# A change to a kernel

A Trainium2 kernel in Tile. Each change is traced through the code before it is run; then its result is given, and at the end why.

## The inputs

From the reference program:

~~~python
D_MODEL = 1024
BATCH = 1
SEQ = 512
DEPTH = 1
SC_WIDTH = D_MODEL // 4
SC_GROUPS = 4
SC_KERNEL = 3
SB_HEAD_DIM = 64
SB_HEADS = (D_MODEL // 4) // SB_HEAD_DIM
SB_WIDTH = SB_HEADS * SB_HEAD_DIM
SB_BLOCK = 128
SSM_INNER = D_MODEL // 2
SSM_HEAD_DIM = 64
SSM_HEADS = SSM_INNER // SSM_HEAD_DIM
SSM_GROUPS = 2
SSM_STATE = 64
SSM_CONV = 4
SSM_CHUNK = 256
SSM_CONV_DIM = SSM_INNER + 2 * SSM_GROUPS * SSM_STATE
N_BRANCH = 3
FFN_HIDDEN = -(-8 * D_MODEL // (3 * 256)) * 256
NORM_EPS = 1e-6
N_MOD = 6
PROJ_SIZES = (SC_WIDTH, SC_WIDTH, SC_WIDTH,
              SB_WIDTH, SB_WIDTH, SB_WIDTH,
              SSM_INNER, SSM_CONV_DIM, SSM_HEADS,
              D_MODEL, D_MODEL, D_MODEL)
IN_PROJ = sum(PROJ_SIZES)
kernel_name = "hybrid_shortconv_stickbreak_ssd_block"
_drawn_inputs = setup_inputs
def setup_inputs(seed: int = 0) -> dict:
    key = jax.random.key(seed)
    ks = jax.random.split(key, 24)
    f32 = jnp.float32
    def nrm(k, shape, fan_in):
        return jax.random.normal(k, shape, f32) * (fan_in ** -0.5)
    def gain(k, shape):
        return 1.0 + 0.05 * jax.random.normal(k, shape, f32)
    dt0 = jnp.exp(jax.random.uniform(ks[14], (DEPTH, SSM_HEADS), f32,
                                     jnp.log(1e-3), jnp.log(1e-1)))
    return {
        "x": jax.random.normal(ks[0], (BATCH, SEQ, D_MODEL), f32),
        "c": jax.random.normal(ks[1], (BATCH, D_MODEL), f32),
        "mod_w": nrm(ks[2], (DEPTH, D_MODEL, N_MOD * D_MODEL), D_MODEL),
        "mod_b": 0.02 * jax.random.normal(ks[3], (DEPTH, N_MOD * D_MODEL), f32),
        "g_pre_mix": gain(ks[4], (DEPTH, D_MODEL)),
        "g_post_mix": gain(ks[5], (DEPTH, D_MODEL)),
        "g_pre_ffn": gain(ks[6], (DEPTH, D_MODEL)),
        "g_post_ffn": gain(ks[7], (DEPTH, D_MODEL)),
        "w_in": nrm(ks[8], (DEPTH, D_MODEL, IN_PROJ), D_MODEL),
        "sc_conv_w": nrm(ks[9], (DEPTH, SC_KERNEL, SC_WIDTH), SC_KERNEL),
        "ssm_conv_w": nrm(ks[10], (DEPTH, SSM_CONV, SSM_CONV_DIM), SSM_CONV),
        "ssm_conv_b": 0.02 * jax.random.normal(ks[11], (DEPTH, SSM_CONV_DIM), f32),
        "ssm_dt_bias": dt0 + jnp.log(-jnp.expm1(-dt0)),
        "ssm_a_log": jnp.log(jax.random.uniform(ks[12], (DEPTH, SSM_HEADS), f32, 1.0, 16.0)),
        "ssm_d": 1.0 + 0.1 * jax.random.normal(ks[13], (DEPTH, SSM_HEADS), f32),
        "ssm_norm_w": gain(ks[15], (DEPTH, SSM_INNER)),
        "w_sc_out": nrm(ks[16], (DEPTH, SC_WIDTH, D_MODEL), SC_WIDTH),
        "w_sb_out": nrm(ks[17], (DEPTH, SB_WIDTH, D_MODEL), SB_WIDTH),
        "w_ssm_out": nrm(ks[18], (DEPTH, SSM_INNER, D_MODEL), SSM_INNER),
        "w_o": nrm(ks[19], (DEPTH, D_MODEL, D_MODEL), D_MODEL),
        "w_ffn_in": nrm(ks[20], (DEPTH, D_MODEL, 2 * FFN_HIDDEN), D_MODEL),
        "w_ffn_out": nrm(ks[21], (DEPTH, FFN_HIDDEN, D_MODEL), FFN_HIDDEN),
    }
def setup_inputs(seed=0):
    import zlib
    import numpy as np
    out = dict(_drawn_inputs(seed))
    spreads = {}
    factors = {'ssm_conv_b': 8.0, 'ssm_d': 8.0, 'ssm_norm_w': 5.535}
    for name, (base, spread) in spreads.items():
        noise = np.random.default_rng([zlib.crc32(name.encode()), seed]).standard_normal(out[name].shape)
        drawn = base * np.exp(spread * noise) if base else spread * noise
        out[name] = __import__('jax').numpy.asarray(drawn.astype(out[name].dtype))
    for name, factor in factors.items():
        out[name] = (out[name] * factor).astype(out[name].dtype)
    return out
~~~

## The kernel

This version passes the check below. Parts that the changes do not touch are left out, as marked.

~~~python
from contextlib import ExitStack, nullcontext
import concourse.bass as bass
import concourse.tile as tile
from concourse import mybir
from concourse._compat import with_exitstack
F32 = mybir.dt.float32
FR = mybir.dt.float32r
AF = mybir.ActivationFunctionType
ALU = mybir.AluOpType
PSUM = bass.MemoryType.PSUM
P = 128
T = 512
NTB = T // P
D = 1024
KD = D // P
FFN = 2816
MF = FFN // P
EPS = 1e-6
NT2 = 41
LOOK = 3
LATE = 3
C_SCB, C_SCC, C_SCX = 0, 256, 512
C_Q, C_K, C_V = 768, 1024, 1280
C_Z, C_XBC, C_DT = 1536, 2048, 2816
C_GATE = (2824, 3848, 4872)
@with_exitstack
def hybrid_block(ctx: ExitStack, tc, x, c, mod_w, mod_b, g_pre_mix, g_post_mix, g_pre_ffn,
# ... lines 28 to 31 left out
    vec, act, pool, pe = nc.vector, nc.scalar, nc.gpsimd, nc.tensor
    x, out = x[0], out[0]
    mod_w, mod_b, w_in = mod_w[0], mod_b[0], w_in[0]
    w_o, w_ffn_in, w_ffn_out = w_o[0], w_ffn_in[0], w_ffn_out[0]
    w_sc_out, w_sb_out, w_ssm_out = w_sc_out[0], w_sb_out[0], w_ssm_out[0]
    cp = ctx.enter_context(tc.tile_pool(name="cp", bufs=1))
    wp = ctx.enter_context(tc.tile_pool(name="wp", bufs=4))
    sm = ctx.enter_context(tc.tile_pool(name="sm", bufs=2))
    gp = ctx.enter_context(tc.tile_pool(name="gp", bufs=1))
    ps = ctx.enter_context(tc.tile_pool(name="ps", bufs=8, space=PSUM))
    def bank(name):
        return ps.tile([P, 512], F32, tag="bank", name=name)
    def half(hf):
        return slice(hf * 512, hf * 512 + 512)
    def blk(tb):
        return slice(tb * P, (tb + 1) * P)
    act.preload_act_table_set("natural_log_exp_and_others")
    hh = gp.tile([P, KD, T], FR, tag="h_hi", name="hh")
    hl = gp.tile([P, KD, T], FR, tag="h_lo", name="hl")
    ma = ExitStack()
    tp = ma.enter_context(tc.tile_pool(name="tp", bufs=1))
    def t2(name, dt=F32):
        return tp.tile([P, 512], dt, tag="t2", name=name, bufs=NT2)
    c8 = cp.tile([P, KD], F32, name="c8")
    nc.scalar.dma_start(c8, c[0].rearrange("(p r) -> p r", r=KD))
    def raw_tile():
        return wp.tile([P, 2048], F32, tag="wraw", name="wraw", bufs=3)
    def load_start(k):
        mwt = raw_tile().rearrange("p (r j n) -> p r j n", r=KD, j=2)
        for j in range(2):
            nc.sync.dma_start(
                mwt[:, :, j, :],
                mod_w[:, j * D + k * P:j * D + (k + 1) * P].rearrange("(p r) n -> p r n", r=KD))
        return mwt
    NX = 5
    XM = (4, 5, 0, 1, 2)
    def load_wx(k):
        wr = [t2("wxr")[:, 0:256], t2("wxr")[:, 0:384]]
        nc.sync.dma_start(wr[0], w_in[blk(k), C_XBC + 512:C_XBC + 768])
        nc.sync.dma_start(wr[1], w_in[blk(k), C_XBC:C_XBC + 384])
        return wr
    mws = {0: load_start(0)}
    xn = [[t2("xn") for _ in range(2)] for _ in range(NTB)]
    wrs = {}
    for tb in range(NTB):
        for hf in range(2):
            nc.sync.dma_start(xn[tb][hf], x[blk(tb), half(hf)])
        if tb == 1:
            wrs[0] = load_wx(0)
# ... lines 81 to 84 left out
    rows = cp.tile([P, P], F32, name="rows")
    R_GMIX, R_MODB, R_SC, R_SSM, R_CB, R_NW = 0, 8, 32, 38, 62, 68
    early = ((R_GMIX, g_pre_mix), (R_MODB, mod_b[0:2 * D].unsqueeze(0)))
    late = ((R_SC, sc_conv_w[0]), (R_SSM, ssm_conv_w[0]), (R_CB, ssm_conv_b),
            (R_NW, ssm_norm_w))
    def load_rows(eng, parts):
        for r0, src in parts:
            s2 = src.rearrange("a (r q) -> (a r) q", q=P)
            r0 = r0 + 32 if r0 >= 32 else r0
            eng.dma_start(rows[r0:r0 + s2.shape[0], :], s2)
    load_rows(nc.scalar, early)
    eps_c = cp.tile([P, 1], F32, name="eps_c")
    pool.memset(eps_c, EPS)
    one_c = cp.tile([P, 1], F32, name="one_c")
    pool.memset(one_c, 1.0)
    ident = cp.tile([P, P], F32, name="ident")
# ... lines 101 to 103 left out
    ones = cp.tile([P, P], F32, name="ones")
    pool.memset(ones, 1.0)
    onesr = cp.tile([P, P], FR, name="onesr")
    pool.memset(onesr.bitcast(F32), 1.0)
    dtb = cp.tile([P, 8], F32, name="dtb")
    aneg = cp.tile([P, 8], F32, name="aneg")
    dsk = cp.tile([P, 8], F32, name="dsk")
    def load_late():
        load_rows(nc.gpsimd, late)
        nc.gpsimd.dma_start(dtb, ssm_dt_bias[0].partition_broadcast(P))
        nc.gpsimd.dma_start(aneg, ssm_a_log[0].partition_broadcast(P))
        nc.gpsimd.dma_start(dsk, ssm_d[0].partition_broadcast(P))
    def rstd_from(dst, ssum, n):
        act.activation(dst, ssum, AF.Ln, scale=1.0 / n, bias=eps_c)
        act.activation(dst, dst, AF.Exp, scale=-0.5)
    def split(hi, lo, src):
        act.copy(hi, src)
        vec.tensor_tensor(lo, src, hi.bitcast(F32), ALU.subtract)
    def mm3(o, whi, wlo, xhi, xlo, start, stop):
        pe.matmul(o, whi, xhi, start=start, stop=False)
        pe.matmul(o, whi, xlo, start=False, stop=False)
        pe.matmul(o, wlo, xhi, start=False, stop=stop)
    def sigm(dst, src):
        act.activation(dst, src, AF.Exp, scale=-1.0)
        act.activation(dst, dst, AF.Ln, bias=one_c)
        act.activation(dst, dst, AF.Exp, scale=-1.0)
    chunks, pieces, raws = [], [], []
    at = {"dma": 0, "split": 0, "use": 0, "raw": 0}
    def w_cols(src, c0, n=256):
        chunks.append(("cols", [[(0, KD, src[:, c0:c0 + n])]], n, n // P))
    def w_rows(src, k0, nk, fs, ncol):
        chunks.append(("rows", [[(0, nk, src[k0 * P:(k0 + nk) * P, fs])]], ncol,
                       nk * ncol // 1024))
    def load_chunk():
        kind, groups, ncol, npc = chunks[at["dma"]]
        at["dma"] += 1
        got = []
        for parts in groups:
            raw = raw_tile()[:, 0:KD * 256 if kind != "cols" else KD * ncol]
            raw = raw.rearrange("p (k n) -> p k n", n=ncol)
            for k0, nk, src in parts:
                pat = "(p k) n -> p k n" if kind == "mod" else "(k p) n -> p k n"
                nc.sync.dma_start(raw[:, k0:k0 + nk, :], src.rearrange(pat, k=nk))
            got.append(raw)
        if kind == "mod":
            raws.append(got[0])
        for j in range(npc):
            for raw in got:
                pieces.append((kind, raw, ncol, j))
    def split_piece():
        while at["split"] >= len(pieces):
            load_chunk()
        kind, raw, ncol, j = pieces[at["split"]]
        n = {"cols": P, "v": 264, "rows": ncol}[kind]
        nk = {"cols": KD, "v": 2, "rows": 1024 // n}[kind]
        hi = wp.tile([P, 1024], FR, tag="whi", name="whi")[:, 0:nk * n]
        lo = wp.tile([P, 1024], FR, tag="wlo", name="wlo")[:, 0:nk * n]
        hi = hi.rearrange("p (k n) -> p k n", n=n)
        lo = lo.rearrange("p (k n) -> p k n", n=n)
        ks = slice(j * nk, (j + 1) * nk)
        if kind == "cols":
            split(hi, lo, raw[:, :, blk(j)])
        else:
            split(hi[:, :, 0:ncol], lo[:, :, 0:ncol], raw[:, ks, :])
        if kind == "v":
            split(hi[:, :, 256:264], lo[:, :, 256:264], wdr[:, ks, :])
        pieces[at["split"]] = (hi, lo)
        at["split"] += 1
    def piece():
        i = at["use"]
        at["use"] += 1
        while at["split"] < min(i + LOOK, n_pieces):
            with tc.high_priority() if at["split"] < 5 else nullcontext():
                split_piece()
        return pieces[i]
    def mod_chunk():
        i = at["raw"]
        at["raw"] += 1
        while len(raws) <= i:
            load_chunk()
        return raws[i]
    def mod_acc(acc, mw):
        vec.tensor_scalar(acc, mw[:, 0], sc8[:, 0:1], None, op0=ALU.mult)
        for r in range(1, KD):
            vec.scalar_tensor_tensor(acc, mw[:, r], sc8[:, r:r + 1], acc, op0=ALU.mult,
                                     op1=ALU.add)
    V = cp.tile([P, 72], F32, name="V")
    b1p = cp.tile([P, KD], F32, name="b1p")
    sc8 = cp.tile([P, KD], F32, name="sc8")
    ss = sm.tile([P, NTB, 2], F32, name="ss1", bufs=1)
    rs = sm.tile([P, NTB], F32, name="rs1", bufs=1)
    px = {}
    def start_pre(k):
        mw2 = mws.pop(k).rearrange("p r j n -> p r (j n)")
        acc = t2("smacc").rearrange("p (a n) -> p a n", a=2)
        for r in range(2):
            act.activation(acc[:, r, :], mw2[:, r], AF.Copy, scale=sc8[:, r:r + 1])
        return mw2, acc
    def start_mod(k, pre=None):
        mw2, acc = pre or start_pre(k)
        for r in range(2, KD):
            vec.scalar_tensor_tensor(acc[:, r % 2, :], mw2[:, r], sc8[:, r:r + 1],
                                     acc[:, r % 2, :], op0=ALU.mult, op1=ALU.add)
        out_ = sm.tile([P, 256], F32, tag="macc", name="macc")
        vec.tensor_tensor(out_, acc[:, 0, :], acc[:, 1, :], ALU.add)
        return out_
    def start_col(k, acc):
        pm = bank("pm")
        for j in range(2):
            pe.matmul(pm[:, j:j + 1], acc[:, blk(j)], ones[:, 0:1], start=True, stop=True)
        col = sm.tile([P, 2], F32, tag="mcol", name="mcol")
        vec.tensor_scalar(col[:, 0:1], pm[:, 0:1], V[:, R_MODB + k:R_MODB + k + 1], None,
                          op0=ALU.add)
        vec.tensor_scalar(col[:, 1:2], pm[:, 1:2], b1p[:, k:k + 1],
                          V[:, R_GMIX + k:R_GMIX + k + 1], op0=ALU.add, op1=ALU.mult)
        return col
    def start_tr(k, pt, tb):
        pe.transpose(pt[:, blk(tb)], xn[tb][k // 4][:, blk(k % 4)], ident)
    def start_hi(k, pt, col, h32, ts):
        act.activation(hh[:, k, ts], pt[:, ts], AF.Identity, scale=col[:, 1:2], bias=col[:, 0:1])
        act.activation(h32[:, ts], pt[:, ts], AF.Identity, scale=col[:, 1:2], bias=col[:, 0:1])
    def start_lo(k, h32, ts):
        vec.tensor_tensor(hl[:, k, ts], h32[:, ts], hh[:, k, ts].bitcast(F32), ALU.subtract)
    def start_w(k):
        wr = wrs.pop(k)
        wh = wp.tile([P, NX * P], FR, tag="whi", name="wxh")
        wl = wp.tile([P, NX * P], FR, tag="wlo", name="wxl")
        for r_, cs in zip(wr, (slice(0, 256), slice(256, 640))):
            act.copy(wh[:, cs], r_)
            pool.tensor_tensor(wl[:, cs], r_, wh[:, cs].bitcast(F32), ALU.subtract)
        return wh, wl
    def start_mm(k, i, part, ts):
        wh, wl = w
        lhs = (wh, wh, wl)[part]
        rhs = (hh, hl, hh)[part]
        pe.matmul(px[XM[i]][:, ts], lhs[:, blk(i)], rhs[:, k, ts],
                  start=(k == 0 and part == 0 and ts.start == 0),
                  stop=(k == KD - 1 and part == 2), skip_group_check=True)
    def squares(tb, eng2):
        act.activation(t2("sqx"), xn[tb][0], AF.Square, accum_out=ss[:, tb, 0:1])
        if eng2 is act:
            act.activation(t2("sqx"), xn[tb][1], AF.Square, accum_out=ss[:, tb, 1:2])
        else:
            vec.scalar_tensor_tensor(t2("sqx"), xn[tb][1], 1.0, xn[tb][1], op0=ALU.mult,
                                     op1=ALU.mult, accum_out=ss[:, tb, 1:2])
    def x_scale(t0):
        tr = slice(t0, t0 + 2)
        vec.tensor_tensor(rs[:, tr], ss[:, tr, 0], ss[:, tr, 1], ALU.add)
        rstd_from(rs[:, tr], rs[:, tr], D)
        for tb in (t0, t0 + 1):
            vec.tensor_scalar(xn[tb][0], xn[tb][0], rs[:, tb:tb + 1], None, op0=ALU.mult)
    dcol = cp.tile([P, 4], F32, name="dcol")
    ET = mybir.EngineType
    with tc.manual_schedule(engines={ET.PE, ET.DVE, ET.Activation, ET.Pool}):
        act.activation(sc8, c8, AF.Exp, scale=-1.0)
        vec.tensor_scalar(sc8, sc8, 1.0, None, op0=ALU.add)
        vec.reciprocal(sc8, sc8)
        vec.tensor_tensor(sc8, sc8, c8, ALU.mult)
        acc = start_mod(0)
        pv = bank("pv")
        pe.transpose(pv[:, 0:24], rows[0:24, :], ident[0:24, 0:24])
        tsa, tsb, tsall = slice(0, 256), slice(256, 512), slice(0, 512)
        squares(0, act)
# ... lines 267 to 269 left out
        vec.tensor_copy(V[:, 0:24], pv[:, 0:24])
        vec.tensor_scalar(b1p, V[:, R_MODB + 8:R_MODB + 16], 1.0, None, op0=ALU.add)
        x_scale(0)
        col = start_col(0, acc)
# ... lines 274 to 280 left out
        squares(3, vec)
        for part in range(2):
            for i in range(NX):
                start_mm(0, i, part, tsa)
        x_scale(2)
        pt2 = bank("pt")
# ... lines 287 to 292 left out
        acc = start_mod(1, pre)
        start_lo(0, h32, tsb)
        for k in range(KD):
# ... lines 296 to 298 left out
            if k + 3 < KD:
                mws[k + 3] = load_start(k + 3)
            ts = tsall if k else tsb
            def part_mm(part):
                for i in range(NX):
                    start_mm(k, i, part, ts)
            part_mm(0)
            if k == 0:
# ... lines 307 to 313 left out
            if more:
# ... lines 315 to 324 left out
                if k < 2:
                    for tb in (2 * k, 2 * k + 1):
                        vec.tensor_scalar(xn[tb][1], xn[tb][1], rs[:, tb:tb + 1], None,
                                          op0=ALU.mult)
            part_mm(1)
            if more:
                w = wn
            if k == KD - 2:
                act.activation(aneg, aneg, AF.Exp)
                vec.tensor_scalar(aneg, aneg, -1.0, None, op0=ALU.mult)
                d2 = dsk.rearrange("p (m e) -> p m e", e=2)
                vec.tensor_copy(dcol[0:64, :], d2[0:64, :, 0])
                vec.tensor_copy(dcol[64:128, :], d2[64:128, :, 1])
    pv = bank("pv2")
    pe.transpose(pv[:, 32:72], rows[64:104, :], ident[64:104, 64:104])
    vec.tensor_copy(V[:, 32:72], pv[:, 32:72])
    ut = tp.tile([P, P], F32, name="ut")
    pool.affine_select(out=ut, in_=ones, compare_op=ALU.is_ge, fill=0.0, base=0,
                       pattern=[[1, P]], channel_multiplier=-1)
    negones = tp.tile([P, P], FR, name="negones")
# ... lines 345 to 348 left out
    negtri = tp.tile([P, P], FR, name="negtri")
    vec.tensor_copy(negtri, tmpt[:, 0:P])
    sel = tp.tile([P, 8, P], FR, name="sel")
# ... lines 352 to 359 left out
    x16 = gp.tile([P, 8, T], F32, tag="x16", name="xs")
    xs = [x16[:, m, :] for m in range(6)]
    vt = [x16[:, 6 + m, :] for m in range(2)]
    def ssm_conv(m, src):
        xp = tp.tile([P, T + 3], F32, tag="xp", name="xp", bufs=2)
        pool.memset(xp[:, 0:3], 0.0)
        act.copy(xp[:, 3:], src)
        cv = t2("cv")
        def wcol(k):
            return V[:, R_SSM + 6 * k + m:R_SSM + 6 * k + m + 1]
        vec.tensor_scalar(cv, xp[:, 3:], wcol(3), V[:, R_CB + m:R_CB + m + 1], op0=ALU.mult,
                          op1=ALU.add)
        for k in (2, 1, 0):
            vec.scalar_tensor_tensor(cv, xp[:, k:k + T], wcol(k), cv, op0=ALU.mult, op1=ALU.add)
        sigm(xs[m], cv)
        pool.tensor_tensor(xs[m], cv, xs[m], ALU.mult)
    for m in XM:
        ssm_conv(m, px[m])
    def cm_tile(pt, w):
        for k in range(KD):
            mm3(pt, w[0][:, k, :], w[1][:, k, :], hh[:, k, :], hl[:, k, :], k == 0, k == KD - 1)
    def w_mod(part, q4):
        n0 = part * D + q4 * 256
        chunks.append(("mod", [[(0, KD, mod_w[:, n0:n0 + 256])]], 256, 0))
    def w_proj(mp):
        cs = slice(mp * 256, (mp + 1) * 256)
        chunks.append(("cols", [[(0, 2, w_sc_out[:, cs]), (2, 2, w_sb_out[:, cs]),
                                 (4, 4, w_ssm_out[:, cs])]], 256, 2))
    mods = [(p_, q4) for p_ in (2, 3, 4) for q4 in range(4)]
    w_cols(w_in, C_XBC + 384, P)
    chunks.append(("v", [[(0, KD, w_in[:, C_V:C_V + 256])]], 256, 4))
    for c0 in (C_Q, C_K, C_SCC, C_SCX, C_SCB, C_Z, C_Z + 256):
        w_cols(w_in, c0)
    for b in range(3):
        w_cols(w_in, C_GATE[b])
    nm = 0
    for mp in range(4):
        for j in range(3):
            if mp < 3:
                w_cols(w_in, C_GATE[j] + (mp + 1) * 256)
                for _ in range((2, 1, 1)[j]):
                    w_mod(*mods[nm])
                    nm += 1
        w_proj(mp)
    for _ in range(2):
        for kp in range(4):
            w_rows(w_o, 2 * kp, 2, slice(0, D), D)
    for mp in range(MF // 2):
        chunks.append(("cols", [[(0, KD, w_ffn_in[:, o + mp * 256:o + (mp + 1) * 256])]
                                for o in (0, FFN)], 256, 2))
    for hf in range(2):
        for k0 in range(0, MF, 4):
            w_rows(w_ffn_out, k0, min(4, MF - k0), half(hf), 512)
            if hf == 0 and k0 // 4 < 4:
                w_mod(5, k0 // 4)
    n_pieces = sum(ch[3] * len(ch[1]) for ch in chunks)
    dt = cp.tile([P, NTB, 8], F32, name="dt")
    wdr = cp.tile([P, KD, 8], F32, name="wdr")
    nc.gpsimd.dma_start(wdr, w_in[:, C_DT:C_DT + 8].rearrange("(k p) n -> p k n", p=P))
    px3 = bank("xbc3")
    cm_tile(px3, piece())
    pvts = [bank("pvt") for _ in range(NTB)]
    for k in range(KD):
        if k % 2 == 0:
            vh, vl = piece()
        for tb in range(NTB):
            mm3(pvts[tb][:, 0:264], hh[:, k, blk(tb)], hl[:, k, blk(tb)], vh[:, k % 2, :],
                vl[:, k % 2, :], k == 0, k == KD - 1)
    ssm_conv(3, px3)
    for tb in range(NTB):
        vec.tensor_tensor(dt[:, tb, :], pvts[tb][:, 256:264], dtb, ALU.add)
        act.copy(vt[tb // 2][:, (tb % 2) * 256:(tb % 2) * 256 + 256], pvts[tb][:, 0:256])
    def vblk(tb, h):
        return vt[tb // 2][:, (tb % 2) * 256 + h * 64:(tb % 2) * 256 + h * 64 + 64]
    def small(name):
        return sm.tile([P, NTB, 8], F32, tag="dts", name=name, bufs=4)
    e_ = small("e_")
    vec.scalar_tensor_tensor(e_, dt, -1.0, dt, op0=ALU.mult, op1=ALU.max)
    act.activation(e_, e_, AF.Exp, scale=-1.0)
    r_ = small("r_")
    vec.tensor_scalar(r_, e_, 2.0, None, op0=ALU.add)
    vec.reciprocal(r_, r_)
    vec.tensor_tensor(r_, r_, e_, ALU.mult)
    r2 = small("r2")
    vec.tensor_tensor(r2, r_, r_, ALU.mult)
    pl = small("pl")
    vec.tensor_scalar(pl, r2, 1.0 / 17.0, None, op0=ALU.mult)
    for n in (15, 13, 11, 9, 7, 5, 3):
        vec.scalar_tensor_tensor(pl, pl, 1.0 / n, r2, op0=ALU.add, op1=ALU.mult)
    vec.scalar_tensor_tensor(pl, pl, 1.0, r_, op0=ALU.add, op1=ALU.mult)
    vec.tensor_scalar(dt, dt, 0.0, None, op0=ALU.max)
    vec.scalar_tensor_tensor(dt, pl, 2.0, dt, op0=ALU.mult, op1=ALU.add)
    av = cp.tile([P, NTB, 8], F32, name="av")
    vec.tensor_tensor(av, dt, aneg.unsqueeze(1).to_broadcast([P, NTB, 8]), ALU.mult)
    qhi = [t2("qhi", FR) for _ in range(4)]
    qlo = [t2("qlo", FR) for _ in range(4)]
    khl = [t2("khl", FR) for _ in range(4)]
    own = (slice(0, 64), slice(64, 128))
    for m in range(2):
        pq = bank("pq")
        cm_tile(pq, piece())
        for e in range(2):
            h, a, b = 2 * m + e, own[e], own[1 - e]
            act.activation(qhi[h][a], pq[a], AF.Copy, scale=0.125)
            vec.scalar_tensor_tensor(qlo[h][a], pq[a], 0.125, qhi[h][a].bitcast(F32),
                                     op0=ALU.mult, op1=ALU.subtract)
            pool.tensor_copy(qhi[h][b], qhi[h][a].bitcast(F32))
            pool.tensor_copy(qlo[h][b], qlo[h][a].bitcast(F32))
    for m in range(2):
        pk = bank("pk")
        cm_tile(pk, piece())
        for e in range(2):
            h, a, b = 2 * m + e, own[e], own[1 - e]
            act.copy(khl[h][a], pk[a])
            vec.tensor_tensor(khl[h][b], pk[a], khl[h][a].bitcast(F32), ALU.subtract)
    ybh = [t2("ybh", FR) for _ in range(2)]
    ybl = [t2("ybl", FR) for _ in range(2)]
    def attention():
        def view(t_, cb, n):
            return (t_[:, 0:2 * n] if cb > 1 else t_[:, 0:n]).rearrange(
                "p (e t) -> p e t", t=n)
        def causal(t3):
            for e in range(t3.shape[1]):
                d = t3[:, e, 0:P]
                pool.affine_select(out=d, in_=d, compare_op=ALU.is_gt, fill=0.0, base=0,
                                   pattern=[[1, P]], channel_multiplier=-1)
        def first(pr, cb, heads, st):
            n = T - cb * P
            w = max(n, 256)
            pz = bank("pz")
            for j, h in enumerate(heads):
                for q_ in (qhi, qlo):
                    pe.matmul(pz[:, j * w:(j + 1) * w], khl[h][:, blk(cb)], q_[h][:, T - w:],
                              start=(j == 0 and q_ is qhi), stop=False, skip_group_check=True)
            zv = view(pz, cb, w)[:, :, w - n:]
            et = t2("sb_e")
# ... lines 496 to 502 left out
                def parts():
                    sh, sl = view(t2("sb_hi", FR), cb, n), view(t2("sb_lo", FR), cb, n)
                    vec.tensor_copy(sh, ev)
                    vec.tensor_tensor(sl, ev, sh.bitcast(F32), ALU.subtract)
                    return sh, sl
# ... lines 508 to 553 left out
        po, held, two, three = {}, [], None, None
# ... lines 555 to 566 left out
    def v8(t):
        return t.rearrange("p (h d) -> p h d", h=8)
    ys, zs = [], []
    yc16 = gp.tile([P, 8, T], FR, tag="x16", name="yc")
    ych = [yc16[:, m, :] for m in range(4)]
    ycl = [yc16[:, 4 + m, :] for m in range(4)]
    def ssd():
# ... lines 574 to 584 left out
        acs = cp.tile([P, 5, 8], F32, name="acs")
        tot = sm.tile([P, NTB, 8], F32, name="tot", bufs=1)
# ... lines 587 to 605 left out
        btok = tp.tile([P, 2, P], F32, name="btok", bufs=1)
# ... lines 607 to 614 left out
        wend = sm.tile([P, 2, 8], F32, name="wend")
# ... lines 616 to 692 left out
        for h in range(8):
            queue.append(decays(h))
            yield
            if len(queue) > 2:
                apply(h // 2 - 1, (queue.pop(0), queue.pop(0)))
        apply(3, queue)
        yield
        while len(zs) < 4:
            yield
        for g in range(2):
            sq = [t2("sqy") for _ in range(2)]
# ... lines 704 to 707 left out
            pool.tensor_tensor(sq[0], sq[0], sq[1], ALU.add)
            sh, sl = t2("sqh", FR), t2("sql", FR)
            split(sh, sl, sq[0])
            yield
            pg = bank("pg")
            pe.matmul(pg, onesr, sh, start=True, stop=False)
            pe.matmul(pg, onesr, sl, start=False, stop=True)
            rg = t2("rg")
            rstd_from(rg, pg, 256)
            for j in range(2):
                m = 2 * g + j
                vec.scalar_tensor_tensor(ys[m], ys[m], V[:, R_NW + m:R_NW + m + 1], rg,
                                         op0=ALU.mult, op1=ALU.mult)
                split(ych[m], ycl[m], ys[m])
        yield
    sides = []
    def pump():
        for g in list(sides):
            if next(g, "end") == "end":
                sides.remove(g)
    sides += [attention(), ssd()]
    yah = [t2("yah", FR) for _ in range(2)]
    yal = [t2("yal", FR) for _ in range(2)]
    cvs = []
    for m in range(2):
        p1 = bank("pscc")
        cm_tile(p1, piece())
        cc = t2("cc")
        act.copy(cc, p1)
        cvs.append(cc)
    pump()
    for m in range(2):
# ... lines 740 to 742 left out
        up = tp.tile([P, T + 3], F32, tag="xp", name="up", bufs=2)
# ... lines 744 to 746 left out
        def wcol(k):
            return V[:, R_SC + 2 * k + m:R_SC + 2 * k + m + 1]
        vec.tensor_scalar(cv, up[:, 2:T + 2], wcol(2), None, op0=ALU.mult)
        for k in (1, 0):
            vec.scalar_tensor_tensor(cv, up[:, k:k + T], wcol(k), cv, op0=ALU.mult, op1=ALU.add)
    for m in range(2):
# ... lines 753 to 755 left out
        vec.tensor_tensor(cvs[m], p3, cvs[m], ALU.mult)
        split(yah[m], yal[m], cvs[m])
    for m in range(4):
        pz = bank("pzz")
        cm_tile(pz, piece())
        sg = t2("sgz")
        sigm(sg, pz)
        vec.tensor_tensor(sg, sg, pz, ALU.mult)
        zs.append(sg)
        pump()
    def gate():
        pgt = bank("pgt")
        cm_tile(pgt, piece())
        pump()
        gt = t2("gate")
        sigm(gt, pgt)
        return gt
    gts = [gate() for _ in range(6)]
    G1, SH, SC = ([t2(n) for _ in range(2)] for n in ("G1", "SH", "SC"))
    rows_of = {2: (G1, g_post_mix, 0.0), 3: (SH, None, 0.0), 4: (SC, g_pre_ffn, 1.0)}
    def mods_in_turn(steps, rest):
        def sums(part, q4):
            dsts, gain, plus = rows_of[part]
            n0 = part * D + q4 * 256
            if gain is not None and q4 % 2 == 0:
                nc.gpsimd.dma_start(dsts[q4 // 2],
                                    gain[0, q4 * 256:q4 * 256 + 512].partition_broadcast(P))
            brow = sm.tile([1, 256], F32, tag="brow", name="brow", bufs=2)
            nc.gpsimd.dma_start(brow, mod_b[n0:n0 + 256].unsqueeze(0))
            acc = sm.tile([P, 256], F32, tag="macc", name="macc2")
            mod_acc(acc, mod_chunk())
            vec.tensor_tensor(acc[0:1, :], acc[0:1, :], brow, ALU.add)
            am = sm.tile([P, 2, 256], FR, tag="mah", name="mah", bufs=1)
            split(am[:, 0, :], am[:, 1, :], acc)
            return am
        def row(part, q4, am):
            dsts, gain, plus = rows_of[part]
            dst = dsts[q4 // 2][:, (q4 % 2) * 256:(q4 % 2) * 256 + 256]
            pm = bank("pmr")
            pe.matmul(pm[:, 0:256], onesr, am[:, 0, :], start=True, stop=False)
            pe.matmul(pm[:, 0:256], onesr, am[:, 1, :], start=False, stop=True)
            if gain is None:
                act.copy(dst, pm[:, 0:256])
            else:
                vec.scalar_tensor_tensor(dst, pm[:, 0:256], plus, dst, op0=ALU.add,
                                         op1=ALU.mult)
        last = None
        for n, st_ in enumerate(steps):
            if last is not None:
                row(*last)
            last = st_ + (sums(*st_),)
            yield
            if rest and n % 2:
                yield
        yield
        row(*last)
    mh, ml = [], []
    sides.append(mods_in_turn(mods, True))
    for mp in range(4):
        nxt = []
        if mp < 3:
            nxt = [gate() for _ in range(6)]
        else:
            while sides:
                pump()
        for j in range(2):
            m = 2 * mp + j
            hi, lo = piece()
            acc = None
            for b, (k0, nk, bh, bl) in enumerate(((0, 2, yah, yal), (2, 2, ybh, ybl),
                                                  (4, 4, ych, ycl))):
                pb = bank("pbr")
                for k in range(nk):
                    mm3(pb, hi[:, k0 + k, :], lo[:, k0 + k, :], bh[k], bl[k], k == 0,
                        k == nk - 1)
                gt = gts[2 * b + j]
                vec.tensor_tensor(gt, gt, pb, ALU.mult)
                if b:
                    vec.tensor_tensor(gt, gt, acc, ALU.add)
                acc = gt
            mh.append(t2("mh", FR))
            ml.append(t2("ml", FR))
            split(mh[m], ml[m], acc)
        gts = nxt
    h2h = gp.tile([P, KD, T], FR, tag="h_hi", name="h2h")
    h2l = gp.tile([P, KD, T], FR, tag="h_lo", name="h2l")
    x1 = gp.tile([P, NTB, D], F32, tag="x16", name="x1")
    for tb in range(NTB):
        nc.gpsimd.dma_start(x1[:, tb, :], x[blk(tb), :])
    def wo_mm(pos, tb, w, k):
        for hf in range(2):
            mm3(pos[hf], mh[k][:, blk(tb)], ml[k][:, blk(tb)], w[0][:, 0, half(hf)],
                w[1][:, 0, half(hf)], k == 0, k == KD - 1)
    def x1_chain(tb, pos):
        st = sm.tile([P, 6], F32, tag="st", name="st", bufs=4)
        for hf in range(2):
            sq = t2("sq2")
            act.activation(sq, pos[hf], AF.Square, accum_out=st[:, hf:hf + 1])
        vec.tensor_tensor(st[:, 0:1], st[:, 0:1], st[:, 1:2], ALU.add)
        rstd_from(st[:, 2:3], st[:, 0:1], D)
        xms = []
        for hf in range(2):
            t_ = t2("t2k")
            xv = x1[:, tb, half(hf)]
            vec.scalar_tensor_tensor(t_, pos[hf], st[:, 2:3], G1[hf], op0=ALU.mult,
                                     op1=ALU.mult)
            vec.tensor_tensor(xv, xv, t_, ALU.add)
            act.activation(t_, xv, AF.Square, accum_out=st[:, 3 + hf:4 + hf])
            xm = t2("xm")
            pool.tensor_tensor(xm, xv, SC[hf], ALU.mult)
            xms.append(xm)
        vec.tensor_tensor(st[:, 3:4], st[:, 3:4], st[:, 4:5], ALU.add)
        rstd_from(st[:, 5:6], st[:, 3:4], D)
        for hf in range(2):
            vec.scalar_tensor_tensor(xms[hf], xms[hf], st[:, 5:6], SH[hf], op0=ALU.mult,
                                     op1=ALU.add)
        return xms
    def h2_tiles(tb, xms):
        for q in range(2):
            pt = bank("pt2")
            for j in range(4):
                pe.transpose(pt[:, blk(j)], xms[q][:, blk(j)], ident)
            p3 = pt.rearrange("p (k t) -> p k t", k=4)
            dst = slice(4 * q, 4 * q + 4)
            act.copy(h2h[:, dst, blk(tb)], p3)
            vec.tensor_tensor(h2l[:, dst, blk(tb)], p3, h2h[:, dst, blk(tb)].bitcast(F32),
                              ALU.subtract)
    todo = []
    for tp2 in range(2):
# ... lines 885 to 887 left out
        for k in range(KD - LATE):
            ws[k] = piece()
            for tb in tbs:
                wo_mm(pos[tb], tb, ws[k], k)
            if todo and k >= 2:
                h2_tiles(*todo.pop(0))
        for k in range(KD - LATE, KD):
            ws[k] = piece()
        for tb in tbs:
            for k in range(KD - LATE, KD):
                wo_mm(pos[tb], tb, ws[k], k)
            todo.append((tb, x1_chain(tb, pos[tb])))
    def ffn_mm(pt, w, ts, first, last):
        for k in range(KD):
            mm3(pt[:, ts], w[0][:, k, :], w[1][:, k, :], h2h[:, k, ts], h2l[:, k, ts], k == 0,
                k == KD - 1)
# ... lines 904 to 906 left out
    for i in range(4):
        pf[i], fw[i] = bank("pf"), piece()
        ffn_mm(pf[i], fw[i], lo_t, True, False)
        if i == 2:
            h2_tiles(*todo.pop(0))
    h2_tiles(*todo.pop(0))
    ma.close()
    fp = ctx.enter_context(tc.tile_pool(name="fp", bufs=1))
    fq = ctx.enter_context(tc.tile_pool(name="fq", bufs=2))
    fh = fp.tile([P, MF, T], FR, name="fh")
    fl = fp.tile([P, MF, T], FR, name="fl")
    for i in range(4):
        ffn_mm(pf[i], fw[i], hi_t, False, True)
    for m in range(MF):
        if m < 2:
            pg, pu = pf[2 * m], pf[2 * m + 1]
        else:
            pg, pu = bank("pfg"), bank("pfu")
            for pt in (pg, pu):
                ffn_mm(pt, piece(), all_t, True, True)
        f = fq.tile([P, T], F32, tag="f", name="f")
        sigm(f, pg)
        vec.tensor_tensor(f, f, pg, ALU.mult)
        vec.tensor_tensor(f, f, pu, ALU.mult)
        split(fh[:, m, :], fl[:, m, :], f)
    so = sm.tile([P, NTB, 4], F32, name="so", bufs=1)
    y0 = gp.tile([P, NTB, 512], F32, tag="h_hi", name="y0")
    tt = gp.tile([P, 8, 512], F32, tag="h_lo", name="tt")
    G2 = [tt[:, 0, :], tt[:, 1, :]]
    rows_of[5] = (G2, g_post_ffn, 0.0)
    def fo_mm(o, tb, w, k0, cs):
        for k in range(2):
            mm3(o[:, cs], fh[:, k0 + k, blk(tb)], fl[:, k0 + k, blk(tb)], w[0][:, k, cs],
                w[1][:, k, cs], k0 + k == 0, k0 + k == MF - 1)
    NPF = MF // 2
    for hf in range(2):
        groups = [(tb, bank(f"pfo{tb}"), slice(0, 512)) for tb in range(NTB)]
        if hf:
            groups[-1:] = [(NTB - 1, bank("pfo3a"), lo_t), (NTB - 1, bank("pfo3b"), hi_t)]
        ws = {}
        for i in range(NPF - LATE):
            w = piece()
            for tb, acc, cs in groups:
                fo_mm(acc, tb, w, 2 * i, cs)
            if hf == 0:
                if i == 0:
                    sides.append(mods_in_turn([(5, q4) for q4 in range(4)], False))
                pump()
        for i in range(NPF - LATE, NPF):
            ws[i] = piece()
        for tb, acc, cs in groups:
            for i in range(NPF - LATE, NPF):
                fo_mm(acc, tb, ws[i], 2 * i, cs)
            n = hf + (cs.start > 0)
            act.activation(tt[:, 2 + tb, cs], acc[:, cs], AF.Square, accum_out=so[:, tb, n:n + 1])
            if hf == 0:
                vec.tensor_tensor(y0[:, tb, :], acc, G2[0], ALU.mult)
                continue
            y1 = tt[:, 6 + tb % 2, :]
            vec.tensor_tensor(y1[:, cs], acc[:, cs], G2[1][:, cs], ALU.mult)
            if cs.stop < 512:
                vec.tensor_tensor(so[:, tb, 0:1], so[:, tb, 0:1], so[:, tb, 1:2], ALU.add)
            if n == 1:
                vec.tensor_scalar(so[:, tb, 3:4], so[:, tb, 0:1], 1.0 / D, EPS, op0=ALU.mult,
                                  op1=ALU.add)
# ... lines 972 to 974 left out
            r = so[:, tb, 0:1]
            act.activation(r, so[:, tb, n:n + 1], AF.Ln, scale=1.0 / D,
                           bias=so[:, tb, 3:4])
            act.activation(r, r, AF.Exp, scale=-0.5)
            def fin(eng, ys_, c0, n_):
                eng.scalar_tensor_tensor(xt[:, c0:c0 + n_], ys_, r, xt[:, c0:c0 + n_],
                                         op0=ALU.mult, op1=ALU.add)
            fin(vec, y0[:, tb, :], 0, 512)
            nc.sync.dma_start(out[blk(tb), 0:512], xt[:, 0:512])
            fin(vec, y1, 512, 512)
            nc.scalar.dma_start(out[blk(tb), 512:1024], xt[:, 512:1024])
_INS = ['x', 'c', 'mod_w', 'mod_b', 'g_pre_mix', 'g_post_mix', 'g_pre_ffn', 'g_post_ffn', 'w_in',
        'sc_conv_w', 'ssm_conv_w', 'ssm_conv_b', 'ssm_dt_bias', 'ssm_a_log', 'ssm_d',
        'ssm_norm_w', 'w_sc_out', 'w_sb_out', 'w_ssm_out', 'w_o', 'w_ffn_in', 'w_ffn_out']
_OUTS = [((1, 512, 1024), 'float32')]
def kernel(**inputs):
    import numpy as _np
    import concourse.bacc as _bacc
    from concourse.bass_utils import run_bass_kernel_spmd as _run
    nc = _bacc.Bacc("TRN2", target_bir_lowering=False, num_devices=1)
    arrays, args = {}, []
    for name in _INS:
        a = _np.ascontiguousarray(inputs[name])
        arrays[f"in_{name}_dram"] = a
        args.append(nc.dram_tensor(f"in_{name}_dram", a.shape, mybir.dt.from_np(a.dtype),
                                   kind="ExternalInput").ap())
    for i, (shape, dtype) in enumerate(_OUTS):
        args.append(nc.dram_tensor(f"out_{i}_dram", shape, mybir.dt.from_np(_np.dtype(dtype)),
                                   kind="ExternalOutput").ap())
    with tile.TileContext(nc) as tc:
        hybrid_block(tc, *args)
    r = _run(nc, [arrays], core_ids=[0])
    return r.results[0]["out_0_dram"]
~~~

## The check

Each version is built for the chip and then run in the instruction-level simulator with its race detector on. The run must end, and the outputs must be finite and agree with the reference within bounds. A version can fail by a data race, a semaphore race, a deadlock, NaN or inf, wrong values, a read of memory that it has not written, or a refusal by the build. The simulator fills memory that was never written with NaN and refuses most reads of bytes that still belong to an earlier tile. Tile gives a tile its slot at its first write; tiles of one tag take their slots in the order in which the code first writes them, while other ready work may be reordered; a deadlock over slots is found when the kernel is built. The race detector takes semaphore waits and drains, with what follows from them, as order. Queue order serves between TensorE's matmuls and transposes, except in the row-tile case below; on another engine it does not order a compute instruction's write after an earlier compute instruction's read, whatever the distance. It also counts as data races, when nothing orders them, two engines on one PSUM bank and 32-partition quadrant, reads included; two matmuls from different row tiles of one tiling mode into one bank and quadrant; and two Pool instructions in which different Q7 cores both read or both write the same 16 partitions, the cores being counted from each operand's start partition. A wait on an engine's compute instruction covers its earlier compute instructions. Most reads of SBUF or PSUM bytes last written under another tensor's name are refused, padding included.

## Change 1, to the kernel above

~~~diff
--- before.py
+++ after.py
@@ -142,8 +142,8 @@
             raw = raw_tile()[:, 0:KD * 256 if kind != "cols" else KD * ncol]
             raw = raw.rearrange("p (k n) -> p k n", n=ncol)
             for k0, nk, src in parts:
-                pat = "(p k) n -> p k n" if kind == "mod" else "(k p) n -> p k n"
-                nc.sync.dma_start(raw[:, k0:k0 + nk, :], src.rearrange(pat, k=nk))
+                src = src if kind == "mod" else src.rearrange("(k p) n -> p k n", k=nk)
+                nc.sync.dma_start(raw[:, k0:k0 + nk, :], src)
             got.append(raw)
         if kind == "mod":
             raws.append(got[0])
@@ -182,11 +182,6 @@
         while len(raws) <= i:
             load_chunk()
         return raws[i]
-    def mod_acc(acc, mw):
-        vec.tensor_scalar(acc, mw[:, 0], sc8[:, 0:1], None, op0=ALU.mult)
-        for r in range(1, KD):
-            vec.scalar_tensor_tensor(acc, mw[:, r], sc8[:, r:r + 1], acc, op0=ALU.mult,
-                                     op1=ALU.add)
     V = cp.tile([P, 72], F32, name="V")
     b1p = cp.tile([P, KD], F32, name="b1p")
     sc8 = cp.tile([P, KD], F32, name="sc8")
@@ -204,7 +199,7 @@
         for r in range(2, KD):
             vec.scalar_tensor_tensor(acc[:, r % 2, :], mw2[:, r], sc8[:, r:r + 1],
                                      acc[:, r % 2, :], op0=ALU.mult, op1=ALU.add)
-        out_ = sm.tile([P, 256], F32, tag="macc", name="macc")
+        out_ = t2("macc")[:, 0:256]
         vec.tensor_tensor(out_, acc[:, 0, :], acc[:, 1, :], ALU.add)
         return out_
     def start_col(k, acc):
@@ -378,14 +373,15 @@
     def cm_tile(pt, w):
         for k in range(KD):
             mm3(pt, w[0][:, k, :], w[1][:, k, :], hh[:, k, :], hl[:, k, :], k == 0, k == KD - 1)
-    def w_mod(part, q4):
-        n0 = part * D + q4 * 256
-        chunks.append(("mod", [[(0, KD, mod_w[:, n0:n0 + 256])]], 256, 0))
+    def w_mod(part, hf, rh):
+        n0 = part * D + hf * 512
+        src = mod_w[:, n0:n0 + 512].rearrange("(p r) n -> p r n", r=KD)
+        chunks.append(("mod", [[(0, 4, src[:, 4 * rh:4 * rh + 4, :])]], 512, 0))
     def w_proj(mp):
         cs = slice(mp * 256, (mp + 1) * 256)
         chunks.append(("cols", [[(0, 2, w_sc_out[:, cs]), (2, 2, w_sb_out[:, cs]),
                                  (4, 4, w_ssm_out[:, cs])]], 256, 2))
-    mods = [(p_, q4) for p_ in (2, 3, 4) for q4 in range(4)]
+    mods = [(p_, hf, rh) for p_ in (2, 3, 4) for hf in range(2) for rh in range(2)]
     w_cols(w_in, C_XBC + 384, P)
     chunks.append(("v", [[(0, KD, w_in[:, C_V:C_V + 256])]], 256, 4))
     for c0 in (C_Q, C_K, C_SCC, C_SCX, C_SCB, C_Z, C_Z + 256):
@@ -411,7 +407,7 @@
         for k0 in range(0, MF, 4):
             w_rows(w_ffn_out, k0, min(4, MF - k0), half(hf), 512)
             if hf == 0 and k0 // 4 < 4:
-                w_mod(5, k0 // 4)
+                w_mod(5, k0 // 8, k0 // 4 % 2)
     n_pieces = sum(ch[3] * len(ch[1]) for ch in chunks)
     dt = cp.tile([P, NTB, 8], F32, name="dt")
     wdr = cp.tile([P, KD, 8], F32, name="wdr")
@@ -774,43 +770,46 @@
     G1, SH, SC = ([t2(n) for _ in range(2)] for n in ("G1", "SH", "SC"))
     rows_of = {2: (G1, g_post_mix, 0.0), 3: (SH, None, 0.0), 4: (SC, g_pre_ffn, 1.0)}
     def mods_in_turn(steps, rest):
-        def sums(part, q4):
+        def row(part, hf, am):
             dsts, gain, plus = rows_of[part]
-            n0 = part * D + q4 * 256
-            if gain is not None and q4 % 2 == 0:
-                nc.gpsimd.dma_start(dsts[q4 // 2],
-                                    gain[0, q4 * 256:q4 * 256 + 512].partition_broadcast(P))
-            brow = sm.tile([1, 256], F32, tag="brow", name="brow", bufs=2)
-            nc.gpsimd.dma_start(brow, mod_b[n0:n0 + 256].unsqueeze(0))
-            acc = sm.tile([P, 256], F32, tag="macc", name="macc2")
-            mod_acc(acc, mod_chunk())
-            vec.tensor_tensor(acc[0:1, :], acc[0:1, :], brow, ALU.add)
-            am = sm.tile([P, 2, 256], FR, tag="mah", name="mah", bufs=1)
-            split(am[:, 0, :], am[:, 1, :], acc)
-            return am
-        def row(part, q4, am):
-            dsts, gain, plus = rows_of[part]
-            dst = dsts[q4 // 2][:, (q4 % 2) * 256:(q4 % 2) * 256 + 256]
+            dst = dsts[hf]
             pm = bank("pmr")
-            pe.matmul(pm[:, 0:256], onesr, am[:, 0, :], start=True, stop=False)
-            pe.matmul(pm[:, 0:256], onesr, am[:, 1, :], start=False, stop=True)
+            pe.matmul(pm, onesr, am[:, 0, :], start=True, stop=False)
+            pe.matmul(pm, onesr, am[:, 1, :], start=False, stop=True)
             if gain is None:
-                act.copy(dst, pm[:, 0:256])
+                act.copy(dst, pm)
             else:
-                vec.scalar_tensor_tensor(dst, pm[:, 0:256], plus, dst, op0=ALU.add,
-                                         op1=ALU.mult)
+                vec.scalar_tensor_tensor(dst, pm, plus, dst, op0=ALU.add, op1=ALU.mult)
         last = None
-        for n, st_ in enumerate(steps):
+        for part, hf in steps:
+            n0 = part * D + hf * 512
+            gain = rows_of[part][1]
+            if gain is not None:
+                nc.gpsimd.dma_start(rows_of[part][0][hf],
+                                    gain[0, hf * 512:hf * 512 + 512].partition_broadcast(P))
+            acc = sm.tile([P, 512], F32, tag="macc2", name="macc2", bufs=1)
+            for rh in range(2):
+                mw = mod_chunk()
+                for r in range(4):
+                    c_ = sc8[:, 4 * rh + r:4 * rh + r + 1]
+                    if rh + r == 0:
+                        act.activation(acc, mw[:, r], AF.Copy, scale=c_)
+                    else:
+                        vec.scalar_tensor_tensor(acc, mw[:, r], c_, acc, op0=ALU.mult,
+                                                 op1=ALU.add)
+                    if rest and r == 1:
+                        yield
+                yield
+            nc.gpsimd.dma_start(acc[0:1, :], mod_b[n0:n0 + 512].unsqueeze(0), accum_op=ALU.add)
             if last is not None:
                 row(*last)
-            last = st_ + (sums(*st_),)
-            yield
-            if rest and n % 2:
-                yield
+            am = sm.tile([P, 2, 512], FR, tag="mah", name="mah", bufs=1)
+            split(am[:, 0, :], am[:, 1, :], acc)
+            last = (part, hf, am)
         yield
         row(*last)
     mh, ml = [], []
-    sides.append(mods_in_turn(mods, True))
+    sides.append(mods_in_turn([(p_, hf) for p_ in (2, 3, 4) for hf in range(2)], True))
     for mp in range(4):
         nxt = []
         if mp < 3:
@@ -831,8 +830,9 @@
                 gt = gts[2 * b + j]
                 vec.tensor_tensor(gt, gt, pb, ALU.mult)
                 if b:
-                    vec.tensor_tensor(gt, gt, acc, ALU.add)
-                acc = gt
+                    nc.gpsimd.dma_start(acc, gt, accum_op=ALU.add)
+                else:
+                    acc = gt
             mh.append(t2("mh", FR))
             ml.append(t2("ml", FR))
             split(mh[m], ml[m], acc)
@@ -950,7 +950,7 @@
                 fo_mm(acc, tb, w, 2 * i, cs)
             if hf == 0:
                 if i == 0:
-                    sides.append(mods_in_turn([(5, q4) for q4 in range(4)], False))
+                    sides.append(mods_in_turn([(5, hf) for hf in range(2)], False))
                 pump()
         for i in range(NPF - LATE, NPF):
             ws[i] = piece()
~~~

### Trace

1. Hunks in diff order.
 - `load_chunk`: a "mod" source arrives already rearranged; others keep `(k p) n`.
 - `mod_acc` removed.
 - `start_mod`: `out_` moves from `sm` tag `macc` to a `t2` slot.
 - `w_mod(part, hf, rh)`: four r values by 512 columns per chunk; `mods` is (part, hf, rh).
 - `w_mod(5, k0 // 8, k0 // 4 % 2)`.
 - `mods_in_turn`: 512-wide `acc` (tag `macc2`, bufs=1), `am` [P,2,512] (tag `mah`, bufs=1), bias by an accumulating DMA, full-bank `pmr`, new yields.
 - The gate sum for b>0 becomes an accumulating DMA.
 - The part 5 steps become two.

2. Shapes of a mod chunk. `ncol` is 512, the raw slice is `0:2048`, and "(k n)" with n=512 gives k=4. The source `src[:, 4*rh:4*rh+4, :]` is [128,4,512] and the destination `raw[:, 0:4, :]` matches. Row index is p*8+r, which agrees with `sc8[:, r]` from `c8`. `sc8[:, 4*rh+r]` picks the right column. Count: 3·2·2 = 12 mods, and the consumer uses (2+1+1)·3 = 12. For part 5, k0 = 0,4,8,12 gives (0,0),(0,1),(1,0),(1,1), the order in which the steps read. Agreement throughout.

3. Space. `macc` 2×1 KiB and `brow` 2×1 KiB go; `macc2` adds 2 KiB and `mah` grows from 2 to 4 KiB. The net is zero, and `t2("macc")` uses an existing tag.

4. Is the accumulating DMA legal? It is issued from `nc.gpsimd`, and the Trainium skill's DMA page ties accumulate to SWDGE. F32 to F32 needs no cast. Its page also warns that nothing holds the bytes during the accumulate; here Tile tracks `acc` as written by the DMA, and the `split` that reads it gets a semaphore wait. In `nc.gpsimd.dma_start(acc, gt, accum_op=ALU.add)` the second accumulate (b=2) touches the same `acc` as the first, so it waits as well. `acc` was finished by `vec.tensor_tensor(gt, gt, pb, ALU.mult)`. No hazard found there.

5. `pmr` is now a whole bank, N=512 in F32, which is within one bank. `act.activation(acc, mw[:, r], AF.Copy, scale=c_)` when `rh + r == 0` initialises all 512 columns before any read. The condition holds only for rh=0, r=0. For rh=1, r is at least 0 and the sum is at least 1. Fine.

6. Generator pace. Each step yields after r=1 and after r=3, for both rh: four yields. `gate()` pumps once, after `cm_tile(pgt, piece())`. Pump 1: M0 r0-1; pump 2: M0 r2-3; pump 3: M1; pump 4: M1 done; pump 5: accumulate for step 0, `am0`, then M2. In general M_i starts at pump 2i+1 and ends at pump 2i+2. `row` of step s is traced in the pump that begins step s+2: row0 at pump 9, row1 at pump 13, row2 at pump 17. The old generator reached M8 at pump 13, so the new one lags. Does the lag matter for the three `wraw` slots?

7. Chunk order: G00 M0 M1 G01 M2 G02 M3 P0 | G10 M4 M5 G11 M6 G12 M7 P1 | G20 M8 M9 G21 M10 G22 M11 P2 | P3. Pieces, numbered from G00: G00 0-1, G01 2-3, G02 4-5, P0 6-7, G10 8-9, G11 10-11, G12 12-13, P1 14-15, G20 16-17, G21 18-19, G22 20-21. Using piece i traces splits through i+2 (LOOK=3).

8. First trips. Gate 1 (piece 0) splits piece 2 and loads M0, M1, G01; the slots of earlier, already split chunks serve. Gate 3 (piece 2) loads M2, G02; M0 is read by then and M1 is read at pumps 3-4. Gate 5 loads M3, P0. No trouble.

9. Middle trip, mp=1. Gate 7 (piece 8) loads M4, M5, G11: with M3, M4, M5 unread, G11 waits for M3, read at pumps 7-8 onto an `acc` already allocated. That closes. Gate 9 (piece 10) loads M6, G12: M4, M5, M6 unread, so G12 waits for M4. M4's `acc` (step 2) waits for `am1`, which waits for row0's matmuls at pump 9. Row0's bank follows gate 9's bank, which uses piece 10 of G11, already loadable. G12 is first used at gate 11. No cycle, but the chain is long.

10. mp=2, gates 13 to 18, pieces 16 to 21. Gate 13 loads M8, M9, G21; M6 and M7 must release. M6 needs row1 at pump 13, whose bank follows gate 13's bank on piece 16 (G20, loaded). M7 shares step 3's `acc` with M6 and needs no bank. So G21 arrives.

11. Gate 15 (piece 18) traces split 20 and loads M10, G22. The chunks before G22 are M8, M9, G21, M10. G21 can be released by its splits; M8, M9, M10 then fill all three `wraw` slots, so G22's DMA needs one of them read, and M8 is the first in line. Follow M8:
 - its first reader, at pump 17, is `act.activation(acc, ...)` for step 4, the first write of `macc2`, bufs=1;
 - that slot is released by step 3's `split(am[:, 0, :], am[:, 1, :], acc)`;
 - that split first-writes `am3` in `mah`, bufs=1, which waits for `am2`'s readers, the row2 matmuls;
 - row2 is traced at pump 17 with `pm = bank("pmr")`, after gate 17's `cm_tile(pgt, piece())`. Tiles of tag `bank` are first written in code order, so `pmr` comes after gate 17's `pgt`;
 - gate 17 is the fifth gate of mp=2 and uses piece 20, the first piece of G22;
 - piece 20 comes from G22's raw tile, which waits for M8's slot.

12. Can any slack break it? M9 and M10 are read later than M8 (M9 adds to the same step 4 `acc`, M10 opens step 5), so neither can release first. Spare banks do not help, since the obstacle is first-write order, not bank count. Reordering of ready work does not help either: nothing in the ring is ready. Attention and ssd, still possibly in `sides`, do not change how often this generator advances, since `pump` calls each once. A rotating rather than free-pool slot choice can only add waits.

13. Did the old pace avoid this? M8 was traced at pump 13, before gate 15 even loaded G22, so the ring was absent. This fits the earlier version's passing.

14. Weighing: shapes, space, accumulate ordering and initialisation hold. The ring G22 raw → M8 readers → `macc2` → `mah` → row2 → bank order → piece 20 → G22 does not depend on timing, and slot deadlocks are found at the build. The forecast is a deadlock.

Verdict before the run: it deadlocks (chance of passing: 6 in 100).

### Result

The version deadlocked.

~~~text
DeadlockException: Deadlock detected!
Tile x1_3352 (needed by I-3353, InstDMACopy from kernel.py::844) is waiting for a slot of tag 'x16' of pool 'gp' (bufs=1); all of that tag's slots are held by yc_1091.
Tile macc2_3108 (needed by I-3109, InstActivation from kernel.py::796) is waiting for a slot of tag 'macc2' (without tag= or offset=, a tile's tag is its name) of pool 'sm' (bufs=1); all of that tag's slots are held by macc2_2948.
Tile mah_3104 (needed by I-3105, InstTensorCopy from kernel.py::120) is waiting for a slot of tag 'mah' (without tag= or offset=, a tile's tag is its name) of pool 'sm' (bufs=1); all of that tag's slots are held by mah_2945.
Tile wraw_2993 (needed by I-2994, InstDMACopy from kernel.py::146) is waiting for a slot of tag 'wraw' (without tag= or offset=, a tile's tag is its name) of pool 'wp' (bufs=3); all of that tag's slots are held by wraw_2906, wraw_2908, wraw_2991.
If the tiles on a line above must be live at the same time, raise bufs= for their tag or give some of them another tag.
  line 1004, in kernel: with tile.TileContext(nc) as tc:
~~~

## Trying a fix

Step 11 found this ring: wraw_2993 is G22 behind M8, M9 and M10 (wraw_2906, wraw_2908, wraw_2991), macc2_3108 waits on macc2_2948, and mah_3104 on mah_2945. The repair must trace row2 before gate 17's bank.

~~~diff
--- before.py
+++ after.py
@@ -801,7 +801,7 @@
                         yield
                 yield
+                if rh == 0 and last is not None:
+                    row(*last)
             nc.gpsimd.dma_start(acc[0:1, :], mod_b[n0:n0 + 512].unsqueeze(0), accum_op=ALU.add)
-            if last is not None:
-                row(*last)
             am = sm.tile([P, 2, 512], FR, tag="mah", name="mah", bufs=1)
             split(am[:, 0, :], am[:, 1, :], acc)
~~~

Row2 is now traced at pump 15, and its bank follows gate 15's, which uses piece 18 of G21. So `am2` is freed, step 3 can split, and M8 is read without G22. Row0, row1 and row3 move to pumps 7, 11 and 19, each before the gate or projection that would close a ring. Part 5 still ends in six pumps. Buffers and space are unchanged. The remaining risk is a fault that the build error hid, chiefly in the accumulating DMAs. Chance of passing: 82 in 100.

The patched version passed the check.

The pass confirms that tracing row 2 at pump 15 opens the ring; it was not run on a chip. The patch cures the fault, adds no wait and gives up two pumps between a step's `split` and its row. "The repair must trace row2 before gate 17's bank" is too strong: by the code, `bufs=2` on `mah` would free step 3's `split` as well, but its 4 KiB more per partition would have to be freed elsewhere first, since the pools here leave only about 1 KiB of the about 208 KiB.

## Why change 1 failed

The rule that decides the case is that tiles of one tag are first written in the order in which the code writes them; it comes from the stated check. The order of tag `bank` is read from the code, since the message names no bank. Before the change, the generator reached M8 at pump 13, so its slot did not depend on a chunk that gate 15 loads.

On a chip. The build stops while the instructions are being ordered, so no program exists and nothing reaches a chip.

The trace in hindsight. The forecast of a deadlock was right. Step 11 decided it, with the counts of pumps, chunks and pieces in steps 6, 7 and 10 behind it. Step 13's comparison also holds on recount: the old generator traced M8 at pump 13. Step 12's remark on a rotating slot choice is a guess about the builder, and nothing rested on it.

The patched version keeps the new chunk shapes, the space, the accumulating DMAs and the initialisation, so its pass settles for the check the doubts that steps 2 to 5 closed.

To carry over. When a change alters how often a side generator yields, recount at which pump each prefetched raw chunk is read against the gate that loads the chunk needing its slot, and follow the single-slot tags and the code order of shared PSUM banks between them.
